# A change to a kernel

A Trainium2 kernel in Tile. Each change is traced through the code before it is run; then its result is given, and at the end why.

## The inputs

From the reference program:

~~~python
D_MODEL = 1024
BATCH = 1
SEQ = 512
DEPTH = 1
CHUNK = 64
N_PREV_CHUNKS = 8
HEAD_DIM = 64
N_HEADS_A = 8
REL_CLIP = 128
N_HEADS_B = 8
N_KV_B = 2
N_IDX_HEADS = 8
IDX_DIM = 64
TOPK_MAX = 256
Q_BLOCK = 128
ROPE_THETA = 500000.0
ROT_DIM = HEAD_DIM // 4
D_FF = 2816
EPS = 1e-6
WIDTH_A = N_HEADS_A * HEAD_DIM
WIDTH_B = N_HEADS_B * HEAD_DIM
WIDTH_KV_B = N_KV_B * HEAD_DIM
SPLIT_SIZES = (WIDTH_A, WIDTH_A, WIDTH_A,
               WIDTH_B, WIDTH_KV_B, WIDTH_KV_B,
               N_IDX_HEADS * IDX_DIM, IDX_DIM,
               N_IDX_HEADS,
               D_MODEL, D_MODEL)
D_IN = sum(SPLIT_SIZES)
N_MIXERS = 2
SB_HEADS = 16
SB_HEAD_DIM = D_MODEL // SB_HEADS
LRU_WIDTH = D_MODEL
LRU_BLOCKS = 16
LRU_BLOCK_W = LRU_WIDTH // LRU_BLOCKS
LRU_C = 8.0
CONV_W = 4
NORM_EPS = 1e-6
_drawn_inputs = setup_inputs
def setup_inputs(seed=0):
    out = dict(first_inputs(seed))
    for name, value in second_inputs(seed + 1).items():
        if name != "x":
            out[name + "_2"] = value
    return out
def setup_inputs(seed=0):
    import zlib
    import numpy as np
    out = dict(_drawn_inputs(seed))
    spreads = {}
    factors = {'n1_g': 4.362,
     'n2_g': 4.548,
     'rel_bias': 4.402,
     'n3_g': 6.512,
     'l0_ff1_norm_2': 6.249,
     'l0_mix_norm_2': 4.459,
     'l0_sb_q_norm_2': 8.0,
     'l0_sb_k_norm_2': 8.0,
     'l0_ff2_norm_2': 8.0}
    for name, (base, spread) in spreads.items():
        noise = np.random.default_rng([zlib.crc32(name.encode()), seed]).standard_normal(out[name].shape)
        drawn = base * np.exp(spread * noise) if base else spread * noise
        out[name] = __import__('jax').numpy.asarray(drawn.astype(out[name].dtype))
    for name, factor in factors.items():
        out[name] = (out[name] * factor).astype(out[name].dtype)
    return out
~~~

## The kernel

This version passes the check below.

~~~python
from contextlib import ExitStack
import numpy as np
import concourse.bass as bass
import concourse.tile as tile
from concourse import mybir
from concourse._compat import with_exitstack
F32 = mybir.dt.float32
F32R = mybir.dt.float32r
AF = mybir.ActivationFunctionType
OP = mybir.AluOpType
PSUM = bass.MemoryType.PSUM
P = 128
S = 512
D = 1024
KD = 8
DFF = 2816
NF = 22
EPS = 1e-6
NEG = -1e30
TAKEN = -3e38
T_QI, T_KI, T_QA, T_KA, T_QB, T_KB, T_GA, T_GB = 0, 4, 5, 9, 13, 17, 18, 26
N_T = 34
VCOLS = 648
VH = 324
G_N1, G_N2, G_N3, G_NF, G_F1, G_MX, G_F2 = range(7)
class Flow:
    def __init__(self):
        self.t = 0
        self.due = []
        self.dense = None
    def at(self, delay, fn):
        self.due.append((self.t + delay, fn))
    def fire(self):
        while True:
            now = [d for d in self.due if d[0] <= self.t]
            if not now:
                return
            self.due = [d for d in self.due if d[0] > self.t]
            for _, fn in now:
                fn()
    def pull(self, n):
        for _ in range(n):
            got = 0 if self.dense is None else next(self.dense, 0)
            self.t += 1
            self.fire()
            if got == 0:
                self.dense = None
            if got != 1:
                return False
        return True
    def settle(self):
        while self.due:
            self.t += 1
            self.fire()
@with_exitstack
def block_kernel(ctx: ExitStack, tc: tile.TileContext, a, out):
    nc = tc.nc
    dve, act, pe, pool = nc.vector, nc.scalar, nc.tensor, nc.gpsimd
    consts = ctx.enter_context(tc.tile_pool(name="consts", bufs=1))
    wpool = ctx.enter_context(tc.tile_pool(name="wpool", bufs=3))
    slots = ctx.enter_context(tc.tile_pool(name="slots", bufs=NSLOT))
    small = ctx.enter_context(tc.tile_pool(name="small", bufs=12))
    psum = ctx.enter_context(tc.tile_pool(name="psum", bufs=8, space=PSUM))
    if MANUAL is not None:
        ctx.enter_context(tc.manual_schedule(**MANUAL))
    def sl(dt=F32):
        return slots.tile([P, S], dt, name="sl", tag="sl")
    def bank():
        return psum.tile([P, S], F32, name="ps", tag="ps")
    plan = []
    for n in range(2 * NF):
        plan.append((a["f1_in"][n], 1024))
    def out_chunks(w):
        for m in range(KD):
            for k0, nk in ((0, 8), (8, 8), (16, 6)):
                plan.append((w[m][:, k0 * P:(k0 + nk) * P], nk * P))
    def v_chunks(w, half):
        for c0, nk in ((0, 3), (3, 3), (6, 2)):
            plan.append((w[half][:, c0 * VH:(c0 + nk) * VH], nk * VH))
    def sv_chunks(half):
        for c in range(4):
            plan.append((a["sb_v"][half][:, c * 1024:(c + 1) * 1024], 1024))
    out_chunks(a["f1_out"])
    v_chunks(a["mix_v"], 0)
    for n in MIX_HEAD:
        plan.append((a["mix_t"][n], 1024))
    v_chunks(a["mix_v"], 1)
    for n in MIX_BODY:
        plan.append((a["mix_t"][n], 1024))
    for m in range(KD):
        plan.append((a["br"][m][:, :512], 512))
    for m in range(KD):
        plan.append((a["br"][m][:, 512:], 512))
    for m in range(KD):
        plan.append((a["w_out"][m], 1024))
    for n in range(2 * NF):
        plan.append((a["f2_in"][n], 1024))
    out_chunks(a["f2_out"])
    for n in range(2 * NF):
        plan.append((a["f3_in"][n], 1024))
    out_chunks(a["f3_out"])
    for kind, n in SB_ORDER:
        if kind == "v":
            sv_chunks(n)
        else:
            plan.append((a["sb_qk"][n], 1024))
            plan.append((a["sb_qk"][8 + n], 1024))
    for m in range(KD):
        plan.append((a["sb_o"][m], 1024))
    for n in range(2 * NF):
        plan.append((a["f4_in"][n], 1024))
    out_chunks(a["f4_out"])
    raws, ready, taken = [], [], [0]
    def load_ahead(most=SPLIT_AHEAD + RAW_BUFS):
        while len(raws) < len(plan) and len(raws) < taken[0] + most:
            src, n = plan[len(raws)]
            raw = wpool.tile([P, 1024], F32, name="wraw", tag="wraw", bufs=RAW_BUFS)
            nc.sync.dma_start(raw[:, :n], src)
            raws.append(raw)
    def split_ahead(most=SPLIT_AHEAD):
        while len(ready) < len(plan) and len(ready) < taken[0] + most:
            c = len(ready)
            raw, n = raws[c], plan[c][1]
            wh = wpool.tile([P, 1024], F32R, name="wh", tag="wh", bufs=SPLIT_AHEAD + 1)
            wl = wpool.tile([P, 1024], F32R, name="wl", tag="wl", bufs=SPLIT_AHEAD + 1)
            act.activation(wh[:, :n], raw[:, :n], AF.Copy)
            dve.tensor_tensor(wl[:, :n], raw[:, :n], wh[:, :n].bitcast(F32), op=OP.subtract)
            ready.append((wh, wl))
            raws[c] = None
            load_ahead()
    def weight(src, n):
        c = taken[0]
        assert str(plan[c][0]) == str(src) and plan[c][1] == n, (c, plan[c], src)
        got = ready[c]
        ready[c] = None
        taken[0] = c + 1
        load_ahead()
        return got
    def split(x):
        h = sl(F32R)
        l = sl(F32R)
        act.activation(h, x, AF.Copy)
        dve.tensor_tensor(l, x, h.bitcast(F32), op=OP.subtract)
        return h, l
    def mm3(ps, wh, wl, xh, xl, start, stop):
        pe.matmul(ps, wh, xh, start=start, stop=False)
        pe.matmul(ps, wh, xl, start=False, stop=False)
        pe.matmul(ps, wl, xh, start=False, stop=stop)
    x = [consts.tile([P, S], F32, name=f"x{k}") for k in range(KD)]
    gains = consts.tile([P, 58], F32, name="gains")
    nc.scalar.dma_start(gains, a["gains"])
    load_ahead(1)
    for k in range(KD):
        nc.sync.dma_start(x[k], a["x"][k])
    load_ahead()
    cmat = consts.tile([P, 4 * P], F32, name="cmat")
    nc.scalar.dma_start(cmat, a["cmat"])
    ones = cmat[:, 0:P]
    ident = cmat[:, P:2 * P]
    later = cmat[:, 2 * P:3 * P]
    halves = cmat[:, 3 * P:4 * P]
    act.preload_act_table_set("natural_log_exp_and_others")
    def gain(n, k):
        return gains[:, n * 8 + k:n * 8 + k + 1]
    epst = consts.tile([P, 1], F32, name="epst")
    dve.memset(epst, EPS)
    def rsqrt(out_t, ps, scale):
        y = sl()
        act.activation(y, ps, AF.Ln, scale=scale, bias=epst)
        act.activation(y, y, AF.Exp, scale=-0.5)
        t = sl()
        dve.scalar_tensor_tensor(t, y, -0.5 * scale, y, op0=OP.mult, op1=OP.mult)
        dve.scalar_tensor_tensor(t, ps, EPS / scale, t, op0=OP.add, op1=OP.mult)
        dve.scalar_tensor_tensor(out_t, t, 1.5, y, op0=OP.add, op1=OP.mult)
    class Norm:
        def __init__(self):
            self.acc = None
        def add(self, t, scale=1.0):
            if self.acc is None:
                self.acc = sl()
                act.activation(self.acc, t, AF.Square, scale=scale)
            else:
                sq = sl()
                act.activation(sq, t, AF.Square, scale=scale)
                dve.tensor_tensor(self.acc, self.acc, sq, op=OP.add)
        def total(self):
            ps = bank()
            pe.matmul(ps, ones, self.acc, start=True, stop=True)
            return ps
        def rstd(self):
            ps = self.total()
            act.preload_act_table_set("natural_log_exp_and_others")
            r = sl()
            rsqrt(r, ps, 1.0 / D)
            return r
    def scaled_split(t, g):
        h = sl(F32R)
        l = sl(F32R)
        act.activation(h, t, AF.Copy, scale=g)
        dve.scalar_tensor_tensor(l, t, g, h.bitcast(F32), op0=OP.mult, op1=OP.subtract)
        return h, l
    def proj(ps, src, n, xs, k0=0, total=KD):
        wh, wl = weight(src, n)
        nk = n // P
        for k in range(nk):
            c = slice(k * P, (k + 1) * P)
            mm3(ps, wh[:, c], wl[:, c], xs[k0 + k][0], xs[k0 + k][1], k0 + k == 0, k0 + k == total - 1)
            if k == nk - 1:
                split_ahead()
            yield 1
    def run(g):
        for _ in g:
            pass
    def ffn(xs, rstd, w_in, w_out, done, lag=2, at=0):
        hid = []
        rs = None
        wait = []
        def finish(pg, pu):
            g = sl()
            dve.tensor_tensor(g, pg, rs, op=OP.mult)
            act.activation(g, g, AF.Silu)
            dve.tensor_tensor(g, pu, g, op=OP.mult)
            hid.append(split(g))
        for f in range(NF):
            pg, pu = bank(), bank()
            run(proj(pg, w_in[2 * f], 1024, xs))
            run(proj(pu, w_in[2 * f + 1], 1024, xs))
            wait.append((pg, pu))
            if f == at:
                rs = rstd()
            if f + 1 >= lag:
                for w in wait:
                    finish(*w)
                wait = []
        for m in range(KD):
            ps = bank()
            for k0, nk in ((0, 8), (8, 8), (16, 6)):
                run(proj(ps, w_out[m][:, k0 * P:(k0 + nk) * P], nk * P, hid, k0, NF))
            t = sl()
            dve.scalar_tensor_tensor(t, ps, 0.5, rs, op0=OP.mult, op1=OP.mult)
            dve.tensor_tensor(x[m], x[m], t, op=OP.add)
            done(m)
    norm = Norm()
    xs = []
    split_ahead(1)
    for k in range(KD):
        xs.append(scaled_split(x[k], gain(G_N1, k)))
    split_ahead()
    for k in range(KD):
        norm.add(x[k])
    later_r = consts.tile([P, P], F32R, name="later_r")
    dve.tensor_copy(later_r, later)
    ones_r = consts.tile([P, P], F32R, name="ones_r")
    dve.tensor_copy(ones_r, ones)
    cc = consts.tile([P, KD], F32, name="cc")
    dve.tensor_tensor(cc, gains[:, G_NF * 8:G_NF * 8 + 8], gains[:, G_F1 * 8:G_F1 * 8 + 8], op=OP.mult)
    qg = consts.tile([P, 1], F32, name="qg")
    dve.tensor_scalar(qg, gains[:, 56:57], 0.125, None, op0=OP.mult)
    adm = consts.tile([P, P], F32, name="adm")
    pool.memset(adm, 0.0)
    pool.memset(adm[0:64, 64:128], NEG)
    nrm2 = Norm()
    hs = []
    def done1(m):
        nrm2.add(x[m])
        hs.append(scaled_split(x[m], gain(G_N2, m)))
    ffn(xs, norm.rstd, a["f1_in"], a["f1_out"], done1, lag=3, at=1)
    F = Flow()
    cs = [sl(), sl()]
    nc.scalar.dma_start(cs[0], a["rope"][0])
    nc.scalar.dma_start(cs[1], a["rope"][1])
    turned = [sl(), sl(), sl()]
    for t in turned:
        pool.memset(t, 0.0)
    def column_of(r, out_c):
        pt = bank()
        for b in range(4):
            pe.transpose(pt[:, b * P:(b + 1) * P], r[:, b * P:(b + 1) * P], ident)
        for b in range(4):
            dve.tensor_copy(out_c[:, b:b + 1], pt[:, b * P:b * P + 1])
    rcol = consts.tile([P, 4], F32, name="rcol")
    state = {}
    T = {}
    def evac(ps, scale=1.0):
        t = sl()
        if scale == 1.0:
            dve.tensor_tensor(t, ps, state["r"], op=OP.mult)
        else:
            dve.scalar_tensor_tensor(t, ps, scale, state["r"], op0=OP.mult, op1=OP.mult)
        return t
    def rope(t, n):
        r = turned.pop(0)
        turned.append(r)
        for b in (0, 64):
            nc.scalar.dma_start(r[b:b + 8, :], t[b + 8:b + 16, :])
            nc.scalar.dma_start(r[b + 8:b + 16, :], t[b:b + 8, :])
        def finish():
            u = sl()
            dve.tensor_tensor(u, r, cs[1], op=OP.mult)
            dve.tensor_tensor(t, t, cs[0], op=OP.mult)
            dve.tensor_tensor(t, t, u, op=OP.add)
            F.at(STACK_LAG, stack)
        def stack():
            if n == T_KI:
                T[n] = split(t)
            elif n == T_KB:
                T[n] = stack_k(t, LOW), stack_k(t, HIGH)
            else:
                T[n] = stack_q(t, LOW), stack_q(t, HIGH)
        F.at(ROPE_LAG, finish)
    def t_tile(n):
        ps = bank()
        yield from proj(ps, a["mix_t"][n], 1024, hs)
        def finish():
            scale = 0.125 if n < T_KI or T_QA <= n < T_KA or T_QB <= n < T_KB else 1.0
            t = evac(ps, scale)
            if n <= T_KI or T_QB <= n <= T_KB:
                F.at(2, lambda: rope(t, n))
            elif T_QA <= n < T_QB:
                F.at(2, lambda: stack_a(t, n))
            else:
                T[n] = t
        F.at(1, finish)
    def stack_a(t, n):
        f = stack_q if n < T_KA else stack_k
        T[n] = f(t, LOW), f(t, HIGH)
    vab = [sl() for _ in range(4)]
    vb = consts.tile([P, 4, 136], F32, name="vb")
    wsc = consts.tile([P, 4, 8], F32, name="wsc")
    def v_tile(half):
        pv = [bank() for _ in range(4)]
        for c0, nk in ((0, 3), (3, 3), (6, 2)):
            wh, wl = weight(a["mix_v"][half][:, c0 * VH:(c0 + nk) * VH], nk * VH)
            for b in range(4):
                for k in range(nk):
                    kk = c0 + k
                    hh, hl = hs[kk][0][:, b * P:(b + 1) * P], hs[kk][1][:, b * P:(b + 1) * P]
                    c = slice(k * VH, (k + 1) * VH)
                    pe.matmul(pv[b][:, :VH], hh, wh[:, c], start=kk == 0, stop=False)
                    pe.matmul(pv[b][:, :VH], hh, wl[:, c], start=False, stop=False)
                    pe.matmul(pv[b][:, :VH], hl, wh[:, c], start=False, stop=kk == KD - 1)
                if b == 3:
                    split_ahead()
                yield 1
        def finish():
            for b in range(4):
                r = rcol[:, b:b + 1]
                if half == 0:
                    dve.tensor_scalar(vb[:, b, :], pv[b][:, :136], r, None, op0=OP.mult)
                    dve.tensor_scalar(vab[b][:, :VH - 136], pv[b][:, 136:VH], r, None, op0=OP.mult)
                else:
                    dve.tensor_scalar(vab[b][:, VH - 136:], pv[b][:, :VH], r, None, op0=OP.mult)
            if half == 0:
                dve.tensor_scalar(wsc, vb[:, :, 128:136], 8.0 ** -0.5, None, op0=OP.mult)
        if half == 0:
            state["r"] = nrm2.rstd()
            F.at(6, lambda: column_of(state["r"], rcol))
            F.at(7, finish)
        else:
            F.at(1, finish)
    def head_dense():
        yield from v_tile(0)
        for n in MIX_HEAD:
            yield from t_tile(n)
    ga = {}
    oa, ob = [None] * 4, [None] * 4
    def body_dense():
        yield from v_tile(1)
        for n in MIX_BODY:
            yield from t_tile(n)
        for m in range(KD):
            ps = bank()
            yield from proj(ps, a["br"][m][:, :512], 512, oa, 0, 4)
            def finish(ps=ps, m=m):
                t = sl()
                act.copy(t, ps)
                ga[m] = t
            F.at(1, finish)
    bmask = [adm, None, None, None]
    def scores():
        rl = {}
        items = [(i, h) for i in (3, 2, 1) for h in range(8)]
        def add(i, h, t):
            n = (i + 1) * P
            dve.scalar_tensor_tensor(bmask[i][:, :n], t[:, :n], wsc[:, i, h:h + 1], bmask[i][:, :n],
                                     op0=OP.mult, op1=OP.add)
        prev = None
        for i, h in items:
            n = (i + 1) * P
            if h == 0:
                bmask[i] = sl()
                pool.memset(bmask[i][:, :n], 0.0)
                pool.memset(bmask[i][0:64, n - 64:n], NEG)
            ps = bank()
            mm_pair(ps, T[T_QI + h // 2][h % 2], T[T_KI], i)
            t = sl()
            act.activation(t[:, :n], ps[:, :n], AF.Relu)
            if prev is not None:
                add(*prev)
            prev = (i, h, t)
            yield 1
        add(*prev)
        yield 1
    def topk():
        for i in (1, 2, 3):
            n = (i + 1) * P
            sc = bmask[i]
            for _ in range(16):
                m8 = small.tile([P, 8], F32, name="m8")
                dve.max(m8, sc[:, :n])
                yield 1
                dve.match_replace(sc[:, :n], m8, sc[:, :n], TAKEN)
                yield 1
            dve.tensor_scalar(sc[:, :n], sc[:, :n], 0.5 * TAKEN, NEG, op0=OP.is_gt, op1=OP.mult)
            yield 1
    def attention(items):
        live = {}
        def front(t, g):
            score, add, v_of, i, emit = items[t]
            n = (i + 1) * P
            ps = bank()
            score(ps, i, g)
            s = sl()
            mx = small.tile([P, 1], F32, name="mx")
            sm = small.tile([P, 1], F32, name="sm")
            dve.tensor_tensor_reduce(s[:, :n], ps[:, :n], add(i, g), -1.0, 3e38, OP.add, OP.min, mx)
            act.activation(s[:, :n], s[:, :n], AF.Exp, bias=mx, scale=-1.0, accum_out=sm)
            live[t, g] = (s, sm)
        def norm_(t, g):
            s, sm = live[t, g]
            n = (items[t][3] + 1) * P
            dve.reciprocal(sm, sm)
            act.activation(s[:, :n], s[:, :n], AF.Copy, scale=sm)
        def turn(t, g):
            s, _ = live[t, g]
            i = items[t][3]
            pt = bank()
            for j in range(i + 1):
                pe.transpose(pt[:, j * P:(j + 1) * P], s[:, j * P:(j + 1) * P], ident)
            st = sl()
            act.copy(st[:, :(i + 1) * P], pt[:, :(i + 1) * P])
            live[t, g] = st
        def back(ts):
            po = bank()
            for b, t in enumerate(ts):
                _, _, v_of, i, _ = items[t]
                for j in range(i + 1):
                    for g, hr in enumerate((LOW, HIGH)):
                        pe.matmul(po[hr, b * P:(b + 1) * P], v_of(j)[:, hr], live[t, g][:, j * P:(j + 1) * P],
                                  start=j == 0, stop=j == i)
            for b, t in enumerate(ts):
                items[t][4](po[:, b * P:(b + 1) * P], items[t][3])
                del live[t, 0], live[t, 1]
        nt = len(items)
        for t in range(nt + BACK + 1):
            for g in range(2):
                if t < nt:
                    front(t, g)
                if TURN <= t < nt + TURN:
                    turn(t - TURN, g)
                if g and t >= BACK and (t - BACK) % 2:
                    back((t - BACK - 1, t - BACK))
                for _ in range(TOPK_STEP):
                    next(tk, 0)
                yield 1
                if t < nt:
                    norm_(t, g)
    def emitter(store, n):
        box = {"n": 0}
        def emit(po, i):
            if not box["n"]:
                box["o"] = sl()
            act.copy(box["o"][:, i * P:(i + 1) * P], po)
            box["n"] += 1
            if box["n"] == 4:
                store[n] = split(box["o"])
        return emit
    LOW, HIGH = slice(0, 64), slice(64, 128)
    def stack_q(t, hr):
        q = sl(F32R)
        lo = HIGH if hr is LOW else LOW
        act.activation(q[hr], t[hr], AF.Copy)
        dve.tensor_tensor(q[lo], t[hr], q[hr].bitcast(F32), op=OP.subtract)
        return q
    def stack_k(t, hr):
        kh, kl = sl(F32R), sl(F32R)
        lo = HIGH if hr is LOW else LOW
        act.activation(kh[hr], t[hr], AF.Copy)
        dve.tensor_tensor(kl[hr], t[hr], kh[hr].bitcast(F32), op=OP.subtract)
        act.activation(kh[lo], t[hr], AF.Copy)
        dve.tensor_tensor(kl[lo], t[hr], kh[hr].bitcast(F32), op=OP.subtract)
        return kh, kl
    def mm_pair(ps, q, k, i):
        n = max((i + 1) * P, 256)
        for x_, part in enumerate(k):
            pe.matmul(ps[:, :n], q[:, i * P:(i + 1) * P], part[:, :n], start=x_ == 0, stop=x_ == 1)
    bias = {}
    def bias_of(h):
        bias[h] = sl()
        nc.gpsimd.dma_start(bias[h], a["bias"][h])
        pool.memset(bias[h][0:64, S - 64:S], NEG)
    items_a, items_b = [], []
    for n in range(4):
        ea, eb = emitter(oa, n), emitter(ob, n)
        def add_a(i, g, n=n):
            h = 2 * n + g
            if i == 0 and h + 2 < 8:
                bias_of(h + 2)
            return bias[h][:, S - (i + 1) * P:]
        for i in range(4):
            items_a.append((lambda ps, i, g, n=n: mm_pair(ps, T[T_QA + n][g], T[T_KA + n][g], i), add_a,
                            lambda j, n=n: vab[j][:, n * P:(n + 1) * P], i, ea))
            items_b.append((lambda ps, i, g, n=n: mm_pair(ps, T[T_QB + n][g], T[T_KB][g], i),
                            lambda i, g: bmask[i][:, :(i + 1) * P], lambda j: vb[:, j, 0:128], i, eb))
    items_b.sort(key=lambda item: item[3])
    F.dense = head_dense()
    while F.pull(1):
        pass
    F.dense = body_dense()
    bias_of(0)
    bias_of(1)
    credit = 0.0
    def weave(side, rate):
        nonlocal credit
        for _ in side:
            credit += rate
            k = int(credit)
            credit -= k
            F.pull(k)
    while T_QI + 3 not in T:
        F.pull(1)
    weave(scores(), RATE_SC)
    while T_KA not in T:
        F.pull(1)
    F.pull(2)
    tk = topk()
    weave(attention(items_a + items_b), RATE_AB)
    while F.pull(1):
        pass
    F.settle()
    mg = []
    def gates(m):
        if m < KD:
            for t in (T[T_GB + m], T[T_GA + m]):
                act.activation(t, t, AF.Sigmoid)
    gates(0)
    gates(1)
    for m in range(KD):
        pb = bank()
        run(proj(pb, a["br"][m][:, 512:], 512, ob, 0, 4))
        gates(m + 2)
        sa, sb = T.pop(T_GA + m), T.pop(T_GB + m)
        pool.tensor_tensor(sa, ga[m], sa, op=OP.mult)
        dve.tensor_tensor(sb, pb, sb, op=OP.mult)
        dve.tensor_tensor(sa, sa, sb, op=OP.add)
        mg.append(split(sa))
    norm = Norm()
    xs = []
    for m in range(KD):
        ps = bank()
        run(proj(ps, a["w_out"][m], 1024, mg))
        dve.tensor_tensor(x[m], ps, x[m], op=OP.add)
        norm.add(x[m])
        xs.append(scaled_split(x[m], gain(G_N3, m)))
    nf, nf1 = Norm(), Norm()
    ys = []
    def done2(m):
        nf.add(x[m])
        nf1.add(x[m], gain(G_NF, m))
        ys.append(scaled_split(x[m], cc[:, m:m + 1]))
    ffn(xs, norm.rstd, a["f2_in"], a["f2_out"], done2)
    def rstd_pair():
        r = nf.rstd()
        ps = nf1.total()
        m1 = sl()
        dve.tensor_tensor(m1, ps, r, op=OP.mult)
        dve.tensor_tensor(m1, m1, r, op=OP.mult)
        r2 = sl()
        rsqrt(r2, m1, 1.0 / D)
        dve.tensor_tensor(r2, r2, r, op=OP.mult)
        state["nf"] = r
        return r2
    nx = Norm()
    zs = []
    def done3(m):
        nx.add(x[m])
        zs.append(scaled_split(x[m], gain(G_MX, m)))
    def ffn3_norm():
        r2 = rstd_pair()
        for m in range(KD):
            dve.scalar_tensor_tensor(x[m], x[m], gain(G_NF, m), state["nf"], op0=OP.mult, op1=OP.mult)
        return r2
    ffn(ys, ffn3_norm, a["f3_in"], a["f3_out"], done3)
    F = Flow()
    v = [[None, None] for _ in range(4)]
    rcol2 = consts.tile([P, 4], F32, name="rcol2")
    Q, K = {}, {}
    def sv_tile(half):
        pv = [bank() for _ in range(4)]
        for c in range(4):
            wh, wl = weight(a["sb_v"][half][:, c * 1024:(c + 1) * 1024], 1024)
            for b in range(4):
                for k in range(2):
                    kk = c * 2 + k
                    hh, hl = zs[kk][0][:, b * P:(b + 1) * P], zs[kk][1][:, b * P:(b + 1) * P]
                    cl = slice(k * S, (k + 1) * S)
                    pe.matmul(pv[b], hh, wh[:, cl], start=kk == 0, stop=False)
                    pe.matmul(pv[b], hh, wl[:, cl], start=False, stop=False)
                    pe.matmul(pv[b], hl, wh[:, cl], start=False, stop=kk == KD - 1)
                    if b == 3 and k == 1:
                        split_ahead()
                    yield 1
        def finish():
            for b in range(4):
                v[b][half] = sl()
                dve.tensor_scalar(v[b][half], pv[b], rcol2[:, b:b + 1], None, op0=OP.mult)
        F.at(1, finish)
    def qk_tile(n, which, g):
        ps = bank()
        yield from proj(ps, a["sb_qk"][n], 1024, zs)
        if "r2" not in state:
            state["r2"] = nx.rstd()
            F.at(7, lambda: column_of(state["r2"], rcol2))
        def first():
            t = sl()
            dve.tensor_tensor(t, ps, state["r2"], op=OP.mult)
            sq = sl()
            act.activation(sq, t, AF.Square)
            F.at(NORM_LAG, lambda: second(t, sq))
        def second(t, sq):
            pm = bank()
            pe.matmul(pm, halves, sq, start=True, stop=True)
            rs = sl()
            rsqrt(rs, pm, 1.0 / 64)
            dve.scalar_tensor_tensor(t, t, g, rs, op0=OP.mult, op1=OP.mult)
            which[n % 8] = t
        F.at(1, first)
    def sb_dense():
        for kind, n in SB_ORDER:
            if kind == "v":
                yield from sv_tile(n)
            else:
                yield from qk_tile(n, Q, qg)
                yield from qk_tile(8 + n, K, gains[:, 57:58])
        for m in range(EARLY):
            early.append((bank(), weight(a["sb_o"][m], 1024)))
            if m == 0:
                split_ahead()
        for k in range(7):
            while os_[k] is None:
                yield 2
            for ps, (wh, wl) in early:
                c = slice(k * P, (k + 1) * P)
                mm3(ps, wh[:, c], wl[:, c], *os_[k], k == 0, False)
                yield 1
    early = []
    COLS = {0: (0, 0), 1: (1, 0), 3: (1, 384), 2: (2, 0)}
    os_ = [None] * KD
    HALF = (slice(0, 64), slice(64, 128))
    def stick():
        live = {}
        def front(n, bs):
            f = live.setdefault(n, {"lb": [{}, {}], "ls": [{}, {}], "sh": [{}, {}], "sl": [{}, {}]})
            q, k = Q[n], K[n]
            for b in bs:
                pz = [bank(), bank()]
                for sb in range(4):
                    if COLS[sb][0] != b:
                        continue
                    c, w = COLS[sb][1], S - sb * P
                    for g, hr in enumerate(HALF):
                        pe.matmul(pz[g][:, c:c + w], k[hr, sb * P:(sb + 1) * P], q[hr, sb * P:], start=True, stop=True)
                for g in range(2):
                    soft(f, g, b, pz[g])
            for b in bs:
                w = (S, 384, 256)[b]
                for g in range(2):
                    hh, ll = sl(F32R), sl(F32R)
                    ls = f["ls"][g][b]
                    act.activation(hh[:, :w], ls[:, :w], AF.Copy)
                    dve.tensor_tensor(ll[:, :w], ls[:, :w], hh[:, :w].bitcast(F32), op=OP.subtract)
                    f["sh"][g][b], f["sl"][g][b] = hh, ll
        def soft(f, g, b, pz):
            w = 256 if b == 2 else S
            l = sl()
            act.activation(l[:, :w], pz[:, :w], AF.Abs)
            act.activation(l[:, :w], l[:, :w], AF.Exp, scale=-1.0)
            act.activation(l[:, :w], l[:, :w], AF.Ln, bias=1.0)
            t = sl()
            dve.scalar_tensor_tensor(t[:, :w], pz[:, :w], 0.0, l[:, :w], op0=OP.min, op1=OP.subtract)
            dve.scalar_tensor_tensor(l[:, :w], pz[:, :w], 0.0, l[:, :w], op0=OP.max, op1=OP.add)
            diagonal(l, b)
            f["lb"][g][b], f["ls"][g][b] = t, l
        def diagonal(l, b):
            for sb in range(4):
                if COLS[sb][0] == b:
                    d = l[:, COLS[sb][1]:COLS[sb][1] + P]
                    pool.affine_select(d, d, pattern=[[1, P]], compare_op=OP.is_gt, fill=0.0,
                                       base=0, channel_multiplier=-1)
        def middle(n, g):
            f = live[n]
            sp, parts, lb = f["ls"][g], (f["sh"][g], f["sl"][g]), f["lb"][g]
            pc = [bank() for _ in range(3)]
            for sb in (0, 1, 3, 2):
                b, c = COLS[sb]
                for j in range(sb, 4):
                    bj, cj = COLS[j]
                    w = S - j * P
                    dst = pc[b][:, c + (j - sb) * P:c + (j - sb) * P + w]
                    if w == P:
                        pe.matmul(dst, later if j == sb else ones, sp[bj][:, cj:cj + w], start=j == sb, stop=True)
                        continue
                    m = later_r if j == sb else ones_r
                    for x_, part in enumerate(parts):
                        pe.matmul(dst, m, part[bj][:, cj:cj + w], start=j == sb and x_ == 0, stop=False)
            for b in range(3):
                w = 256 if b == 2 else S
                dve.tensor_tensor(lb[b][:, :w], lb[b][:, :w], pc[b][:, :w], op=OP.subtract)
                act.activation(lb[b][:, :w], lb[b][:, :w], AF.Exp)
                diagonal(lb[b], b)
        def back(n):
            lb = live.pop(n)["lb"]
            po = bank()
            for sb in range(4):
                b, c = COLS[sb]
                w = S - sb * P
                for g, hr in enumerate(HALF):
                    cv = (n % 4) * P + g * 64
                    pe.matmul(po[hr, sb * P:], v[sb][n // 4][:, cv:cv + 64], lb[g][b][:, c:c + w],
                              start=sb == 0, stop=sb == 3)
            pair = split(po)
            F.at(4, lambda: os_.__setitem__(n, pair))
        for n in range(KD + 1):
            if n < KD:
                while min(n + 1, 7) not in K and F.pull(1):
                    pass
                while n not in K:
                    F.t += 1
                    F.fire()
                front(n, (1, 2))
            yield 1
            if n:
                middle(n - 1, 0)
            yield 1
            if n < KD:
                front(n, (0,))
            yield 1
            if n:
                middle(n - 1, 1)
            yield 1
            yield 1
            if n:
                while v[0][(n - 1) // 4] is None and F.pull(1):
                    pass
                back(n - 1)
            yield 1
    F.dense = sb_dense()
    while 0 not in K:
        F.pull(1)
    credit = 0.0
    weave(stick(), RATE_SB)
    while F.pull(1):
        pass
    F.settle()
    norm = Norm()
    xs = []
    for m in range(KD):
        if m < EARLY:
            ps, (wh, wl) = early[m]
            c = slice(7 * P, 8 * P)
            mm3(ps, wh[:, c], wl[:, c], *os_[7], False, True)
            split_ahead()
        else:
            ps = bank()
            run(proj(ps, a["sb_o"][m], 1024, os_))
        dve.tensor_tensor(x[m], ps, x[m], op=OP.add)
        norm.add(x[m])
        xs.append(scaled_split(x[m], gain(G_F2, m)))
    def done4(m):
        nc.sync.dma_start(out[m], x[m])
    ffn(xs, norm.rstd, a["f4_in"], a["f4_out"], done4)
NSLOT = 66
RAW_BUFS = 2
SPLIT_AHEAD = 4
MANUAL = dict(engines={mybir.EngineType.PE, mybir.EngineType.Activation, mybir.EngineType.SP})
RATE_SC = 1.0
RATE_AB = 3.2
TOPK_STEP = 2
TURN = 2
ROPE_LAG = 10
STACK_LAG = 5
BACK = 3
RATE_SB = 3.3
NORM_LAG = 11
EARLY = 4
MIX_HEAD = [T_KI, 0, 1, 2, 3]
MIX_BODY = [T_QA, T_KA, T_QA + 1, T_KA + 1, T_QA + 2, T_KA + 2, T_QA + 3, T_KA + 3, T_QB, T_QB + 1, T_QB + 2,
            T_QB + 3, T_KB] + list(range(T_GA, T_GA + 16))
SB_ORDER = [("q", 0), ("v", 0), ("q", 1), ("q", 2), ("q", 3), ("q", 4), ("q", 5), ("v", 1), ("q", 6), ("q", 7)]
def _tiles(w, order=None):
    kk, n = w.shape
    t = w.reshape(kk // P, P, n // P, P).transpose(2, 1, 0, 3).reshape(n // P, P, kk)
    return np.ascontiguousarray(t if order is None else t[order])
def _cols(w, half):
    n = w.shape[1]
    return np.ascontiguousarray(w.reshape(KD, P, n // half, half).transpose(2, 1, 0, 3).reshape(n // half, P, KD * half))
def _rope_consts():
    inv = np.power(np.float32(500000.0), -np.arange(0, 16, 2, dtype=np.float32) / np.float32(16))
    ang = np.arange(S, dtype=np.float32)[None, :] * inv.astype(np.float32)[:, None]
    c = np.ones((P, S), np.float32)
    s = np.zeros((P, S), np.float32)
    for b in (0, 64):
        c[b:b + 16] = np.concatenate([np.cos(ang)] * 2)
        s[b:b + 16] = np.concatenate([-np.sin(ang), np.sin(ang)])
    return np.stack([c, s]).astype(np.float32)
def _const_mats():
    i = np.arange(P)
    ones = np.ones((P, P), np.float32)
    ident = np.eye(P, dtype=np.float32)
    later = (i[:, None] > i[None, :]).astype(np.float32)
    halves = (i[:, None] // 64 == i[None, :] // 64).astype(np.float32)
    return np.concatenate([ones, ident, later, halves], axis=1)
def _layout(inp):
    g = lambda n: np.asarray(inp[n])
    r = {}
    r["x"] = np.ascontiguousarray(g("x")[0].T.reshape(KD, P, S))
    cols = [g("n1_g")[0], g("n2_g")[0], g("n3_g")[0], g("nf_g"), g("l0_ff1_norm_2"), g("l0_mix_norm_2"),
            g("l0_ff2_norm_2")]
    cols = [c.reshape(KD, P).T for c in cols]
    cols += [np.concatenate([g(n)] * 2)[:, None] for n in ("l0_sb_q_norm_2", "l0_sb_k_norm_2")]
    r["gains"] = np.ascontiguousarray(np.concatenate(cols, axis=1))
    r["cmat"] = _const_mats()
    r["rope"] = _rope_consts()
    pair = np.stack([np.arange(NF), NF + np.arange(NF)], axis=1).ravel()
    for n, wi, wo in (("f1", g("ffn1_w_in")[0], g("ffn1_w_out")[0]), ("f2", g("ffn2_w_in")[0], g("ffn2_w_out")[0]),
                      ("f3", g("l0_ff1_w_in_2"), g("l0_ff1_w_out_2")), ("f4", g("l0_ff2_w_in_2"), g("l0_ff2_w_out_2"))):
        r[n + "_in"] = _tiles(wi, pair)
        r[n + "_out"] = _tiles(wo)
    w = g("w_in")[0]
    ofs = np.cumsum([0, 512, 512, 512, 512, 128, 128, 512, 64, 8, 1024, 1024])
    qa, ka, va, qb, kb, vb, qi, ki, wi, ga, gb = (np.arange(ofs[i], ofs[i + 1]) for i in range(11))
    perm = np.concatenate([np.concatenate([np.arange(h * 64, h * 64 + 64), np.arange((h + 4) * 64, (h + 5) * 64)])
                           for h in range(4)])
    r["mix_t"] = _tiles(w[:, np.concatenate([qi, ki, ki, qa, ka, qb[perm], kb, ga, gb])])
    r["mix_v"] = _cols(w[:, np.concatenate([vb, wi, va])], VH)
    q = np.arange(P)[:, None]
    c = np.arange(S)[None, :]
    r["bias"] = np.ascontiguousarray(g("rel_bias")[0][:, np.clip(384 + q - c, -128, 128) + 128])
    br = [_tiles(g("w_branch_a")[0]), _tiles(g("w_branch_b")[0][perm])]
    r["br"] = np.ascontiguousarray(np.concatenate(br, axis=2))
    r["w_out"] = _tiles(g("w_out")[0])
    wq = g("l0_sb_w_qkv_2")
    r["sb_qk"] = _tiles(wq[:, :2048])
    r["sb_v"] = _cols(wq[:, 2048:], S)
    r["sb_o"] = _tiles(g("l0_sb_w_o_2"))
    return r
def kernel(**inputs):
    import concourse.bacc as bacc
    from concourse.bass_utils import run_bass_kernel_spmd as run
    arrays = _layout(inputs)
    nc = bacc.Bacc("TRN2", target_bir_lowering=False, num_devices=1)
    aps = {n: nc.dram_tensor(f"in_{n}_dram", v.shape, mybir.dt.from_np(v.dtype), kind="ExternalInput").ap()
           for n, v in arrays.items()}
    out = nc.dram_tensor("out_0_dram", (KD, P, S), F32, kind="ExternalOutput").ap()
    with tile.TileContext(nc) as tc:
        block_kernel(tc, aps, out)
    r = run(nc, [{f"in_{n}_dram": v for n, v in arrays.items()}], core_ids=[0])
    o = r.results[0]["out_0_dram"].reshape(D, S)
    return np.ascontiguousarray(o.T).reshape(1, S, D)
~~~

## The check

Each version is built for the chip and then run in the instruction-level simulator with its race detector on. The run must end, and the outputs must be finite and agree with the reference within bounds. A version can fail by a data race, a semaphore race, a deadlock, NaN or inf, wrong values, a read of memory that it has not written, or a refusal by the build. The simulator fills memory that was never written with NaN and refuses most reads of bytes that still belong to an earlier tile. Tile gives a tile its slot at its first write; tiles of one tag take their slots in the order in which the code first writes them, while other ready work may be reordered; a deadlock over slots is found when the kernel is built. The race detector takes semaphore waits and drains, with what follows from them, as order. Queue order serves between TensorE's matmuls and transposes, except in the row-tile case below; on another engine it does not order a compute instruction's write after an earlier compute instruction's read, whatever the distance. It also counts as data races, when nothing orders them, two engines on one PSUM bank and 32-partition quadrant, reads included; two matmuls from different row tiles of one tiling mode into one bank and quadrant; and two Pool instructions in which different Q7 cores both read or both write the same 16 partitions, the cores being counted from each operand's start partition. A wait on an engine's compute instruction covers its earlier compute instructions. Most reads of SBUF or PSUM bytes last written under another tensor's name are refused, padding included.

## Change 1, to the kernel above

~~~diff
--- before.py
+++ after.py
@@ -77,9 +77,9 @@
     def v_chunks(w, half):
         for c0, nk in ((0, 3), (3, 3), (6, 2)):
             plan.append((w[half][:, c0 * VH:(c0 + nk) * VH], nk * VH))
-    def sv_chunks(half):
-        for c in range(4):
-            plan.append((a["sb_v"][half][:, c * 1024:(c + 1) * 1024], 1024))
+    def sv_chunks(quarter):
+        for c in range(2):
+            plan.append((a["sb_v"][quarter][:, c * 1024:(c + 1) * 1024], 1024))
     out_chunks(a["f1_out"])
     v_chunks(a["mix_v"], 0)
     for n in MIX_HEAD:
@@ -248,10 +248,6 @@
     split_ahead()
     for k in range(KD):
         norm.add(x[k])
-    later_r = consts.tile([P, P], F32R, name="later_r")
-    dve.tensor_copy(later_r, later)
-    ones_r = consts.tile([P, P], F32R, name="ones_r")
-    dve.tensor_copy(ones_r, ones)
     cc = consts.tile([P, KD], F32, name="cc")
     dve.tensor_tensor(cc, gains[:, G_NF * 8:G_NF * 8 + 8], gains[:, G_F1 * 8:G_F1 * 8 + 8], op=OP.mult)
     qg = consts.tile([P, 1], F32, name="qg")
@@ -592,28 +588,33 @@
         return r2
     ffn(ys, ffn3_norm, a["f3_in"], a["f3_out"], done3)
     F = Flow()
-    v = [[None, None] for _ in range(4)]
+    v = [[None] * 4 for _ in range(2)]
     rcol2 = consts.tile([P, 4], F32, name="rcol2")
     Q, K = {}, {}
-    def sv_tile(half):
-        pv = [bank() for _ in range(4)]
-        for c in range(4):
-            wh, wl = weight(a["sb_v"][half][:, c * 1024:(c + 1) * 1024], 1024)
-            for b in range(4):
-                for k in range(2):
-                    kk = c * 2 + k
+    def sv_tile(quarter):
+        pv = [bank() for _ in range(2)]
+        for c in range(2):
+            wh, wl = weight(a["sb_v"][quarter][:, c * 1024:(c + 1) * 1024], 1024)
+            for k in range(4):
+                kk = c * 4 + k
+                cl = slice(k * 256, (k + 1) * 256)
+                for b in range(4):
                     hh, hl = zs[kk][0][:, b * P:(b + 1) * P], zs[kk][1][:, b * P:(b + 1) * P]
-                    cl = slice(k * S, (k + 1) * S)
-                    pe.matmul(pv[b], hh, wh[:, cl], start=kk == 0, stop=False)
-                    pe.matmul(pv[b], hh, wl[:, cl], start=False, stop=False)
-                    pe.matmul(pv[b], hl, wh[:, cl], start=False, stop=kk == KD - 1)
-                    if b == 3 and k == 1:
+                    dst = pv[b // 2][:, (b % 2) * 256:(b % 2 + 1) * 256]
+                    pe.matmul(dst, hh, wh[:, cl], start=kk == 0 and b % 2 == 0, stop=False)
+                    pe.matmul(dst, hh, wl[:, cl], start=False, stop=False)
+                    pe.matmul(dst, hl, wh[:, cl], start=False, stop=kk == KD - 1 and b % 2 == 1)
+                    if b == 3 and k == 3:
                         split_ahead()
-                    yield 1
+                    if b % 2:
+                        yield 1
         def finish():
-            for b in range(4):
-                v[b][half] = sl()
-                dve.tensor_scalar(v[b][half], pv[b], rcol2[:, b:b + 1], None, op0=OP.mult)
+            for c in range(2):
+                t = sl()
+                for b in range(2):
+                    cl = slice(b * 256, (b + 1) * 256)
+                    dve.tensor_scalar(t[:, cl], pv[c][:, cl], rcol2[:, 2 * c + b:2 * c + b + 1], None, op0=OP.mult)
+                v[c][quarter] = t
         F.at(1, finish)
     def qk_tile(n, which, g):
         ps = bank()
@@ -633,6 +634,8 @@
             rs = sl()
             rsqrt(rs, pm, 1.0 / 64)
             dve.scalar_tensor_tensor(t, t, g, rs, op0=OP.mult, op1=OP.mult)
+            if which is K:
+                pool.tensor_copy(kz[n % 3][HALF[1], :], t[HALF[1], 2 * P:3 * P])
             which[n % 8] = t
         F.at(1, first)
     def sb_dense():
@@ -642,130 +645,147 @@
             else:
                 yield from qk_tile(n, Q, qg)
                 yield from qk_tile(8 + n, K, gains[:, 57:58])
-        for m in range(EARLY):
-            early.append((bank(), weight(a["sb_o"][m], 1024)))
-            if m == 0:
-                split_ahead()
-        for k in range(7):
-            while os_[k] is None:
-                yield 2
-            for ps, (wh, wl) in early:
-                c = slice(k * P, (k + 1) * P)
-                mm3(ps, wh[:, c], wl[:, c], *os_[k], k == 0, False)
-                yield 1
+        for ms in EARLY:
+            for m in ms:
+                early.append((bank(), weight(a["sb_o"][m], 1024)))
+            split_ahead(SPLIT_AHEAD + 1 - len(early))
+            for k in range(7):
+                while os_[k] is None:
+                    yield 2
+                for m in ms:
+                    ps, (wh, wl) = early[m]
+                    c = slice(k * P, (k + 1) * P)
+                    mm3(ps, wh[:, c], wl[:, c], *os_[k], k == 0, False)
+                    yield 1
     early = []
-    COLS = {0: (0, 0), 1: (1, 0), 3: (1, 384), 2: (2, 0)}
     os_ = [None] * KD
     HALF = (slice(0, 64), slice(64, 128))
+    kz = [consts.tile([P, P], F32, name=f"kz{i}") for i in range(3)]
+    for t in kz:
+        pool.memset(t[0:64, :], 0.0)
+    A0, A1, Z2, B1, B0 = range(5)
+    AT = ({0: (A0, 0), 1: (A1, 0), 2: (Z2, 0), 3: (A1, 384)}, {0: (B0, 0), 1: (B1, 0), 2: (Z2, 256), 3: (B1, 384)})
+    nlater = consts.tile([P, P], F32, name="nlater")
+    dve.scalar_tensor_tensor(nlater, later, -1.0, ident, op0=OP.mult, op1=OP.subtract)
+    nones = consts.tile([P, P], F32, name="nones")
+    dve.tensor_scalar(nones, ones, -1.0, None, op0=OP.mult)
+    nlater_r = consts.tile([P, P], F32R, name="nlater_r")
+    dve.tensor_copy(nlater_r, nlater)
+    nones_r = consts.tile([P, P], F32R, name="nones_r")
+    dve.tensor_copy(nones_r, nones)
+    HALF = (slice(0, 64), slice(64, 128))
     def stick():
-        live = {}
-        def front(n, bs):
-            f = live.setdefault(n, {"lb": [{}, {}], "ls": [{}, {}], "sh": [{}, {}], "sl": [{}, {}]})
+        def front(n):
             q, k = Q[n], K[n]
-            for b in bs:
-                pz = [bank(), bank()]
+            z = [bank() for _ in range(5)]
+            started = set()
+            for g, sb in ((0, 1), (1, 1), (0, 3), (1, 3), (0, 0), (1, 0), (0, 2)):
+                b, c = AT[g][sb]
+                pe.matmul(z[b][:, c:c + S - sb * P], k[HALF[g], sb * P:(sb + 1) * P], q[HALF[g], sb * P:],
+                          start=b not in started, stop=True, skip_group_check=True)
+                started.add(b)
+            b, c = AT[1][2]
+            pe.matmul(z[b][:, c:c + 2 * P], kz[(8 + n) % 3], q[:, 2 * P:], start=False, stop=True, skip_group_check=True)
+            return z
+        def diagonal(t, b):
+            for g in range(2):
                 for sb in range(4):
-                    if COLS[sb][0] != b:
+                    if AT[g][sb][0] == b:
+                        d = t[:, AT[g][sb][1]:AT[g][sb][1] + P]
+                        pool.affine_select(d, d, pattern=[[1, P]], compare_op=OP.is_gt, fill=0.0,
+                                           base=0, channel_multiplier=-1)
+        def soft(z):
+            def one(b):
+                t = sl()
+                act.activation(t, z[b], AF.Abs)
+                act.activation(t, t, AF.Exp, scale=-1.0)
+                act.activation(t, t, AF.Ln, bias=1.0)
+                dve.scalar_tensor_tensor(t, z[b], 0.0, t, op0=OP.max, op1=OP.add)
+                diagonal(t, b)
+                return t
+            return one
+        def middle(z, sp, hl, g):
+            for j in (3, 1, 0, 2):
+                bj, cj = AT[g][j]
+                w = S - j * P
+                for sb in range(j, -1, -1):
+                    b, c = AT[g][sb]
+                    dst = z[b][:, c + (j - sb) * P:c + (j - sb) * P + w]
+                    if w == P:
+                        pe.matmul(dst, nlater if j == sb else nones, sp[bj][:, cj:cj + w], start=False, stop=True,
+                                  skip_group_check=True)
                         continue
-                    c, w = COLS[sb][1], S - sb * P
-                    for g, hr in enumerate(HALF):
-                        pe.matmul(pz[g][:, c:c + w], k[hr, sb * P:(sb + 1) * P], q[hr, sb * P:], start=True, stop=True)
-                for g in range(2):
-                    soft(f, g, b, pz[g])
-            for b in bs:
-                w = (S, 384, 256)[b]
-                for g in range(2):
-                    hh, ll = sl(F32R), sl(F32R)
-                    ls = f["ls"][g][b]
-                    act.activation(hh[:, :w], ls[:, :w], AF.Copy)
-                    dve.tensor_tensor(ll[:, :w], ls[:, :w], hh[:, :w].bitcast(F32), op=OP.subtract)
-                    f["sh"][g][b], f["sl"][g][b] = hh, ll
-        def soft(f, g, b, pz):
-            w = 256 if b == 2 else S
-            l = sl()
-            act.activation(l[:, :w], pz[:, :w], AF.Abs)
-            act.activation(l[:, :w], l[:, :w], AF.Exp, scale=-1.0)
-            act.activation(l[:, :w], l[:, :w], AF.Ln, bias=1.0)
-            t = sl()
-            dve.scalar_tensor_tensor(t[:, :w], pz[:, :w], 0.0, l[:, :w], op0=OP.min, op1=OP.subtract)
-            dve.scalar_tensor_tensor(l[:, :w], pz[:, :w], 0.0, l[:, :w], op0=OP.max, op1=OP.add)
-            diagonal(l, b)
-            f["lb"][g][b], f["ls"][g][b] = t, l
-        def diagonal(l, b):
-            for sb in range(4):
-                if COLS[sb][0] == b:
-                    d = l[:, COLS[sb][1]:COLS[sb][1] + P]
-                    pool.affine_select(d, d, pattern=[[1, P]], compare_op=OP.is_gt, fill=0.0,
-                                       base=0, channel_multiplier=-1)
-        def middle(n, g):
-            f = live[n]
-            sp, parts, lb = f["ls"][g], (f["sh"][g], f["sl"][g]), f["lb"][g]
-            pc = [bank() for _ in range(3)]
-            for sb in (0, 1, 3, 2):
-                b, c = COLS[sb]
-                for j in range(sb, 4):
-                    bj, cj = COLS[j]
-                    w = S - j * P
-                    dst = pc[b][:, c + (j - sb) * P:c + (j - sb) * P + w]
-                    if w == P:
-                        pe.matmul(dst, later if j == sb else ones, sp[bj][:, cj:cj + w], start=j == sb, stop=True)
-                        continue
-                    m = later_r if j == sb else ones_r
-                    for x_, part in enumerate(parts):
-                        pe.matmul(dst, m, part[bj][:, cj:cj + w], start=j == sb and x_ == 0, stop=False)
-            for b in range(3):
-                w = 256 if b == 2 else S
-                dve.tensor_tensor(lb[b][:, :w], lb[b][:, :w], pc[b][:, :w], op=OP.subtract)
-                act.activation(lb[b][:, :w], lb[b][:, :w], AF.Exp)
-                diagonal(lb[b], b)
-        def back(n):
-            lb = live.pop(n)["lb"]
+                    hi, lo = hl[bj]
+                    m = nlater_r if j == sb else nones_r
+                    pe.matmul(dst, m, hi[:, cj:cj + w], start=False, stop=True, skip_group_check=True)
+                    pe.matmul(dst, m, lo[:, cj:cj + w], start=False, stop=True, skip_group_check=True)
+        def weights(z, t, b):
+            act.activation(t[b], z[b], AF.Exp)
+            diagonal(t[b], b)
+        def back(n, t):
             po = bank()
             for sb in range(4):
-                b, c = COLS[sb]
-                w = S - sb * P
-                for g, hr in enumerate(HALF):
-                    cv = (n % 4) * P + g * 64
-                    pe.matmul(po[hr, sb * P:], v[sb][n // 4][:, cv:cv + 64], lb[g][b][:, c:c + w],
+                for g in range(2):
+                    b, c = AT[g][sb]
+                    cv = (sb % 2) * 256 + (n % 2) * P + g * 64
+                    pe.matmul(po[HALF[g], sb * P:], v[sb // 2][n // 2][:, cv:cv + 64], t[b][:, c:c + S - sb * P],
                               start=sb == 0, stop=sb == 3)
             pair = split(po)
-            F.at(4, lambda: os_.__setitem__(n, pair))
-        for n in range(KD + 1):
-            if n < KD:
-                while min(n + 1, 7) not in K and F.pull(1):
+            F.at(3, lambda: os_.__setitem__(n, pair))
+        last = None
+        for n in range(KD):
+            while n not in K and F.pull(1):
+                pass
+            while n not in K:
+                F.t += 1
+                F.fire()
+            z = front(n)
+            one = soft(z)
+            sp, hl = {}, {}
+            sp[A1] = one(A1)
+            yield 2
+            sp[A0] = one(A0)
+            yield 2
+            hl[A1] = split(sp[A1])
+            sp[Z2] = one(Z2)
+            yield 2
+            hl[A0] = split(sp[A0])
+            sp[B1] = one(B1)
+            yield 2
+            hl[Z2] = split(sp[Z2])
+            sp[B0] = one(B0)
+            yield 2
+            if n:
+                while v[1][(n - 1) // 2] is None and F.pull(1):
                     pass
-                while n not in K:
-                    F.t += 1
-                    F.fire()
-                front(n, (1, 2))
+                back(n - 1, last)
+            yield 2
+            hl[B1] = split(sp[B1])
+            yield 2
+            hl[B0] = split(sp[B0])
+            yield 2
+            middle(z, sp, hl, 0)
+            weights(z, sp, A1)
+            weights(z, sp, A0)
             yield 1
-            if n:
-                middle(n - 1, 0)
-            yield 1
-            if n < KD:
-                front(n, (0,))
-            yield 1
-            if n:
-                middle(n - 1, 1)
-            yield 1
-            yield 1
-            if n:
-                while v[0][(n - 1) // 4] is None and F.pull(1):
-                    pass
-                back(n - 1)
-            yield 1
+            middle(z, sp, hl, 1)
+            for b in (Z2, B1, B0):
+                weights(z, sp, b)
+            yield 5
+            last = sp
+        yield 7
+        back(KD - 1, last)
     F.dense = sb_dense()
-    while 0 not in K:
-        F.pull(1)
-    credit = 0.0
-    weave(stick(), RATE_SB)
+    for steps in stick():
+        F.pull(steps)
     while F.pull(1):
         pass
     F.settle()
     norm = Norm()
-    xs = []
-    for m in range(KD):
-        if m < EARLY:
+    xs = [None] * KD
+    ne = len(early)
+    for m in [ne] + list(range(ne)) + list(range(ne + 1, KD)):
+        if m < ne:
             ps, (wh, wl) = early[m]
             c = slice(7 * P, 8 * P)
             mm3(ps, wh[:, c], wl[:, c], *os_[7], False, True)
@@ -775,7 +795,7 @@
             run(proj(ps, a["sb_o"][m], 1024, os_))
         dve.tensor_tensor(x[m], ps, x[m], op=OP.add)
         norm.add(x[m])
-        xs.append(scaled_split(x[m], gain(G_F2, m)))
+        xs[m] = scaled_split(x[m], gain(G_F2, m))
     def done4(m):
         nc.sync.dma_start(out[m], x[m])
     ffn(xs, norm.rstd, a["f4_in"], a["f4_out"], done4)
@@ -790,13 +810,13 @@
 ROPE_LAG = 10
 STACK_LAG = 5
 BACK = 3
-RATE_SB = 3.3
 NORM_LAG = 11
-EARLY = 4
+EARLY = ((0, 1), (2,))
 MIX_HEAD = [T_KI, 0, 1, 2, 3]
 MIX_BODY = [T_QA, T_KA, T_QA + 1, T_KA + 1, T_QA + 2, T_KA + 2, T_QA + 3, T_KA + 3, T_QB, T_QB + 1, T_QB + 2,
             T_QB + 3, T_KB] + list(range(T_GA, T_GA + 16))
-SB_ORDER = [("q", 0), ("v", 0), ("q", 1), ("q", 2), ("q", 3), ("q", 4), ("q", 5), ("v", 1), ("q", 6), ("q", 7)]
+SB_ORDER = [("q", 0), ("v", 0), ("q", 1), ("q", 2), ("q", 3), ("v", 1), ("q", 4), ("q", 5), ("v", 2), ("q", 6),
+            ("q", 7), ("v", 3)]
 def _tiles(w, order=None):
     kk, n = w.shape
     t = w.reshape(kk // P, P, n // P, P).transpose(2, 1, 0, 3).reshape(n // P, P, kk)
@@ -851,7 +871,7 @@
     r["w_out"] = _tiles(g("w_out")[0])
     wq = g("l0_sb_w_qkv_2")
     r["sb_qk"] = _tiles(wq[:, :2048])
-    r["sb_v"] = _cols(wq[:, 2048:], S)
+    r["sb_v"] = _cols(wq[:, 2048:], 256)
     r["sb_o"] = _tiles(g("l0_sb_w_o_2"))
     return r
 def kernel(**inputs):
~~~

### Trace

1. The diff, hunk by hunk.
   - `sv_chunks`: two 1024-column chunks per quarter, through tags wraw, wh and wl.
   - Removes consts `later_r` and `ones_r`.
   - `v` becomes 2 × 4 tiles. `sv_tile` uses two banks, each holding two 256-column blocks.
   - `second` adds a Pool copy into `kz[n % 3]`.
   - `sb_dense` runs EARLY in groups.
   - Adds `kz`, `nlater`, `nones` and their F32R copies.
   - `stick` is rewritten: five z banks per head, which `middle` later accumulates onto.
   - The final loop order starts at `ne`. `SB_ORDER` gets four v entries, `_cols` gets 256, and `RATE_SB` goes.

2. Layout of sb_v. `_cols(w, 256)` gives [4, 128, 2048], k-major with 256 columns each. Chunk c covers k = 4c..4c+3, which is `kk = c * 4 + k`. The plan has two chunks per quarter in SB_ORDER order, so `weight`'s assert holds. `back` reads `v[sb // 2][n // 2]` at (sb%2)*256+(n%2)*128+g*64. For n=5, sb=3, g=1 that is tile 1, quarter 2, column 448, matching block 3, head 11.

3. Accumulation bits in `sv_tile`. At kk=0, b=0 the matmul starts and clears the whole bank. At b=1 there is no start, so the clear bits make it overwrite; later ones add. The Trainium skill's PSUM page describes this idiom: one clearing matmul per bank, with other groups in disjoint columns. Stop comes once per bank, at kk=7 with odd b. How groups are checked is not printed; one start and one stop per bank is consistent.

4. Bits in `front`. A1 starts at columns 0:384, and sb=3 then overwrites 384:512. B1 does the same. A0 and B0 are full width. Z2 starts with g=0 at 0:256, and the kz matmul writes 256:512. All 512 columns of each bank are written before `one` reads them. `middle` adds with `start=False` onto set bits, so the sum is z minus the products.

5. Do different row tiles meet in one bank? A banks take only rows 0–63 and B banks only rows 64–127. Z2 takes a 64-row matmul and the 128-row kz matmul, which is a different tiling mode, so TensorE queue order serves. `middle` uses 128 rows. In `back` both halves contract 128 rows, and the outputs lie in different quadrants.

6. kz contents. Rows 0:64 get `pool.memset(t[0:64, :], 0.0)`; rows 64:128 are copied from K columns 256:384. The slot is `n % 3` with n = 8+head, and `front` uses `(8 + n) % 3`. Is a slot overwritten too soon? With 16 pulls per q/k pair or v tile, K is set 12 after its last pull: K0..K7 at 28, 60, 76, 92, 124, 140, 172, 188. A head takes 22 pulls, so fronts fall at 28, 60, 82, 104, 126, 148, 172, 194. Front 2 at 82 precedes K5 at 140; front 4 at 126 precedes K7 at 188. Program order is right, and Tile adds the waits.

7. Banks, limit 8. z takes 5. A v tile holds 2, and one pm or po makes 8; an ending ps is evacuated in the pull where only `pv[0]` is written. At the end, two early banks plus z plus po is 8. The third early bank is written only after os_[6], hence after po of head 6: 3+5. `back(7)` comes after the z reads. No cycle appears.

8. Weight slots, five. Call the first early chunk T. `split_ahead(3)` leaves T and T+1 held with T+2..T+4 ready: five. In the last loop m=3 uses T+3, and its `split_ahead()` asks for T+5..T+7. T+6 waits for T, freed by the `os_[7]` matmuls of m=0. Those need nothing later on ScalarE, so TensorE reaches them. os_[6] becomes set at about pull 207, before `stick` ends, so all three early entries exist and `sb_o` is taken in order.

9. SBUF, bytes per partition: slots 135168, wraw 8192, wh and wl 40960, x 16384, cmat 2048, gains about 256, adm 512, vb 2176, wsc 128, small 1152, five tiny consts 160. That is 207136. kz 1536 and four matrices 2048 bring 210720, against about 212992. It fits narrowly. The slot tag peaks near 57 of 66 (zs 16, os_, v, sp 5, hl 10, last 5, Q/K and work).

10. Pool. The kz copy reads and writes from partition 64 on both sides; memset writes only 0–63. The copied `t` shares slots with affine_select tiles only across a DVE write with waits. Nothing unordered is seen.

11. Arithmetic of `middle`. `nlater` is -(later) - identity, so an allowed entry becomes z - softplus(z) - later terms, equal to the old log-sigmoid form. `hl[bj]` exists for all five banks before `middle`. `weights(z, sp, A1)` and `weights(z, sp, A0)` overwrite sp only after g=0's reads; g=1 reads Z2, B1 and B0.

12. What do masked entries hold? `diagonal(t, b)` in `one` sets sp to 0 for key ≥ query. In a diagonal block the later keys are masked too, so nothing is subtracted there: the bank keeps raw z. Then `act.activation(t[b], z[b], AF.Exp)` runs over the whole bank, before the mask. Previously the argument was `min(z,0) - l` minus a sum, never positive.

13. How big is z? `l0_sb_q_norm_2` and `l0_sb_k_norm_2` are each multiplied by 8.0. With base gains near 1 (their drawing is not printed), q has rms 8 × 0.125 = 1 and k rms 8 over 64 dimensions. The spread of z is about 8 × 8 = 64, with a bound of 512. exp overflows fp32 above about 88.7, some 1.4 spreads, so thousands of masked entries become inf at head 0 already.

14. Does a line close it? `diagonal(t[b], b)` afterwards fills 0.0, so back's matmuls see finite numbers and outputs can stay right. But inf was written to SBUF by the Exp and read by affine_select: an inf on the way. No clamp precedes the Exp.

15. Weighing. Order, slots, banks and indices close. The fault met on every schedule is Exp of unmasked positive z in diagonal blocks. Forecast: inf on the way; the doubt is whether an inf that the select removes is caught, and the unseen base gains.

Verdict before the run: it produces NaN or inf (chance of passing: 27 in 100).

### Result

The version produced NaN or inf.

~~~text
NonfiniteError: dt.float32@ps_11262_set:[[512, 128], [1, 512]]_acted has 1345 nonfinite elements, 2.05230712890625%
~~~

## Trying a fix

Steps 12 to 14 found it: `ps_11262` is a z bank in `weights`, and `_acted` its Exp. The 1345 nonfinite elements are 2.0523 percent of 128 × 512. A repair must bound the argument before Exp; allowed entries are mathematically never positive, so a minimum with 0.0 suits every bank.

~~~diff
--- before.py
+++ after.py
@@ -636,5 +636,5 @@
             dve.scalar_tensor_tensor(t, t, g, rs, op0=OP.mult, op1=OP.mult)
             if which is K:
-                pool.tensor_copy(kz[n % 3][HALF[1], :], t[HALF[1], 2 * P:3 * P])
+                dve.tensor_copy(kz[n % 3][HALF[1], :], t[HALF[1], 2 * P:3 * P])
             which[n % 8] = t
         F.at(1, first)
@@ -721,5 +721,6 @@
                     pe.matmul(dst, m, lo[:, cj:cj + w], start=False, stop=True, skip_group_check=True)
         def weights(z, t, b):
-            act.activation(t[b], z[b], AF.Exp)
+            dve.tensor_scalar(t[b], z[b], 0.0, None, op0=OP.min)
+            act.activation(t[b], t[b], AF.Exp)
             diagonal(t[b], b)
         def back(n, t):
~~~

Exp now sees at most 0.0, so masked entries give at most 1 before `diagonal` clears them. No slot or bank is added. A second fault may have been hidden: the `kz` copy starts at partition 64, so its Q7 cores differ from those of `affine_select` there, and step 10 traced no wait between. VectorE takes that copy. What remains is untested order and rounding in later heads. Chance of passing: 82 in 100.

The patched version passed the check.

The run confirms that bounding the argument of Exp cures the fault; the patched version was not run on a chip. It gives up Exp's direct read of the z bank: each bank first passes through VectorE, and Exp waits for that. The move of the `kz` copy off Pool was not tested alone, so no run shows whether this kernel needed it. The hazard of two Q7 cores on the same 16 partitions is real; what stays open is whether a wait already stood between the two Pool instructions here.

## Why change 1 failed

The check names NaN or inf as a failure, and the message shows how it is applied: it counts the nonfinite elements in the result of the Exp itself, although the select that follows would replace them. Before the change `min(z,0) - l` minus a sum kept the argument of Exp from being positive, masked entries included.

On a chip, not run, the select's fill of 0.0 would likely remove the inf before `back`, so only the checker seems to object.

The trace in hindsight. Step 12 decided it, with the size from step 13 and the missing clamp from step 14. One number of the trace is off: step 9's slot peak near 57 counts `hl` 10 and `last` 5 together, yet `back(n - 1, last)` reads `last` before the splits of B1 and B0, so the peak in `stick` is lower and the closure stands. Recounted: 22 pulls per head, the K and front times, 207136 and 210720 bytes, the spread of 64 and bound of 512.

Step 10 left one pair open: it compares the two sides of the `kz` copy and the memset, but not the cores of the copy, counted from partition 64, with those of `affine_select`, counted from 0. No run decides that pair for the later heads, since the first ended in the nonfinite values and the patched version has the copy on VectorE.

Step 13 rested on base gains near 1, whose drawing is not printed; 1345 elements agree with that size, being 8.1 % of the 16512 masked entries of a bank such as A1. The result settles the doubt of step 15: an inf that a later select removes is still caught. The patched version keeps the z banks, the early weights and the start flags that steps 3 to 9 closed, which supports those closures.

To carry over. When a rewrite feeds raw scores to Exp and masks afterwards, check the argument at masked entries: what used to keep it non-positive may no longer apply there, and an inf counts even if a select later replaces it.
